# A change to a kernel

A Trainium2 kernel in Tile. Each change is traced through the code before it is run; then its result is given, and at the end why.

## The inputs

From the reference program:

~~~python
D_MODEL = 1024
BATCH = 1
SEQ = 1024
DEPTH = 2
CHUNK = 64
N_LEFT_CHUNKS = 8
BAND = (N_LEFT_CHUNKS + 1) * CHUNK
HEAD_DIM = 64
N_HEADS_A = 8
N_HEADS_B = 8
A_W = N_HEADS_A * HEAD_DIM
B_W = N_HEADS_B * HEAD_DIM
MIX_W = A_W + B_W
REL_CLIP = 256
Q_BLOCK = 128
LRU_WIDTH = D_MODEL
LRU_BLOCKS = 4
LRU_BLOCK_W = LRU_WIDTH // LRU_BLOCKS
CONV_WIDTH = 4
LRU_C = 8.0
D_FF = -(-(8 * D_MODEL) // (3 * 256)) * 256
RMS_EPS = 1e-6
N_ATTN_LAYERS = (DEPTH + 1) // 2
N_REC_LAYERS = DEPTH // 2
kernel_name = "hybrid_chunked_sb_rglru_trunk"
_drawn_inputs = setup_inputs
def setup_inputs(seed: int = 0) -> dict:
    key = jax.random.key(seed)
    ks = jax.random.split(key, 24)
    f32 = jnp.float32
    def nrm(k, shape, fan_in):
        return jax.random.normal(k, shape, f32) * (fan_in ** -0.5)
    def gain(k, shape):
        return 1.0 + 0.05 * jax.random.normal(k, shape, f32)
    u = jax.random.uniform(ks[12], (N_REC_LAYERS, LRU_WIDTH), f32, 0.9, 0.999)
    base = u ** (1.0 / LRU_C)
    lam = jnp.log(base) - jnp.log1p(-base)
    return {
        'x': jax.random.normal(ks[0], (BATCH, SEQ, D_MODEL), f32),
        'attn_w_in': nrm(ks[1], (N_ATTN_LAYERS, D_MODEL, 3 * MIX_W), D_MODEL),
        'attn_rel_bias': 0.2 * jax.random.normal(ks[2], (N_ATTN_LAYERS, N_HEADS_A, 2 * REL_CLIP + 1), f32),
        'attn_w_out': nrm(ks[3], (N_ATTN_LAYERS, MIX_W, D_MODEL), MIX_W),
        'rg_w_in': nrm(ks[4], (N_REC_LAYERS, D_MODEL, 2 * LRU_WIDTH), D_MODEL),
        'rg_conv_w': nrm(ks[5], (N_REC_LAYERS, CONV_WIDTH, 1, LRU_WIDTH), CONV_WIDTH),
        'rg_conv_b': 0.01 * jax.random.normal(ks[6], (N_REC_LAYERS, LRU_WIDTH), f32),
        'rg_w_a': nrm(ks[7], (N_REC_LAYERS, LRU_BLOCKS, LRU_BLOCK_W, LRU_BLOCK_W), LRU_BLOCK_W),
        'rg_b_a': 0.01 * jax.random.normal(ks[8], (N_REC_LAYERS, LRU_BLOCKS, LRU_BLOCK_W), f32),
        'rg_w_i': nrm(ks[9], (N_REC_LAYERS, LRU_BLOCKS, LRU_BLOCK_W, LRU_BLOCK_W), LRU_BLOCK_W),
        'rg_b_i': 0.01 * jax.random.normal(ks[10], (N_REC_LAYERS, LRU_BLOCKS, LRU_BLOCK_W), f32),
        'rg_lambda': lam,
        'rg_w_out': nrm(ks[11], (N_REC_LAYERS, LRU_WIDTH, D_MODEL), LRU_WIDTH),
        'norm_mix_pre': gain(ks[13], (DEPTH, D_MODEL)),
        'norm_mix_post': gain(ks[14], (DEPTH, D_MODEL)),
        'norm_ffn_pre': gain(ks[15], (DEPTH, D_MODEL)),
        'norm_ffn_post': gain(ks[16], (DEPTH, D_MODEL)),
        'ffn_w_gate': nrm(ks[17], (DEPTH, D_MODEL, D_FF), D_MODEL),
        'ffn_w_up': nrm(ks[18], (DEPTH, D_MODEL, D_FF), D_MODEL),
        'ffn_w_down': nrm(ks[19], (DEPTH, D_FF, D_MODEL), D_FF),
    }
def setup_inputs(seed=0):
    import zlib
    import numpy as np
    out = dict(_drawn_inputs(seed))
    spreads = {}
    factors = {'rg_b_a': 50.485, 'rg_b_i': 28.122}
    for name, (base, spread) in spreads.items():
        noise = np.random.default_rng([zlib.crc32(name.encode()), seed]).standard_normal(out[name].shape)
        drawn = base * np.exp(spread * noise) if base else spread * noise
        out[name] = __import__('jax').numpy.asarray(drawn.astype(out[name].dtype))
    for name, factor in factors.items():
        out[name] = (out[name] * factor).astype(out[name].dtype)
    return out
~~~

## The kernel

This version passes the check below. Parts that the changes do not touch are left out, as marked.

~~~python
from contextlib import ExitStack, contextmanager, nullcontext
import concourse.bass as bass
import concourse.tile as tile
from concourse import mybir
from concourse.masks import make_identity
from concourse._compat import with_exitstack
F32 = mybir.dt.float32
F32R = mybir.dt.float32r
BF16 = mybir.dt.bfloat16
AF = mybir.ActivationFunctionType
ALU = mybir.AluOpType
PSUM = bass.MemoryType.PSUM
P = 128
S = 1024
D = 1024
KT = D // P
HALF = 512
NT = S // P
FF = 2816
# ... lines 20 to 25 stand in the diff
    r, a = t
    o = [2 * a * P + k * P + 64 * r for k in range(2)]
    return [(slice(64 * k, 64 * k + 64), x[o[k]:o[k] + 64, :]) for k in range(2)]
class HiddenT:
    def __init__(self, trunk, pool):
        self.nc = trunk.nc
        self.half = [tuple(pool.tile([P, KT, HALF], F32R, tag="hT", bufs=4, name=trunk.uid("hT"))
                           for _ in range(2)) for _ in range(2)]
    def take(self, t, pst, scratch, pool):
        nc = self.nc
        if isinstance(t, tuple):
            r, a = t
            hh, hl = (h.rearrange("p k (a t r i) -> p k a t r i", a=2, t=2, r=2)[:, :, a % 2, :, r, :]
                      for h in self.half[a // 2])
            pst = [ps.rearrange("p a (t i) -> p a t i", t=2) for ps in pst]
        else:
            tok = slice((t % 4) * P, (t % 4) * P + P)
            hh, hl = (h[:, :, tok] for h in self.half[t // 4])
        for q, ps in enumerate(pst):
            hi = hh[:, 4 * q:4 * q + 4]
            self.last = nc.scalar.copy(hi, ps).ins
            nc.vector.tensor_tensor(hl[:, 4 * q:4 * q + 4], ps, hi.bitcast(F32), op=ALU.subtract)
class HiddenS:
    GROUPS = ((0, 2), (2, 1), (3, 4))
    def __init__(self, trunk, pool, tf=("tf", 1)):
        self.nc, self.uid, self.tf = trunk.nc, trunk.uid, tf
        self.g = [[pool.tile([P, n, 4, 512], F32R, tag=f"b{i}{z}", name=trunk.uid("hS"))
                   for z in range(2)] for i, (_, n) in enumerate(self.GROUPS)]
    def op(self, i, z, kt, cols):
        for (i0, n), g in zip(self.GROUPS, self.g):
            if i0 <= i < i0 + n:
                return g[z][:, i - i0, kt, cols]
    def take(self, t, pst, scratch, pool):
        nc = self.nc
        hf = scratch.rearrange("p (q a b) -> p q a b", q=2, a=4)
        for q, ps in enumerate(pst):
            nc.scalar.copy(hf[:, q], ps)
        lo, hi = slice(0, 64), slice(64, P)
        b11, b12, b21, b22 = hf[:, 0, :, lo], hf[:, 0, :, hi], hf[:, 1, :, lo], hf[:, 1, :, hi]
        tf = pool.tile([P, 4, 4, 64], F32, tag=self.tf[0], bufs=self.tf[1], name=self.uid("tf"))
        sub = lambda o, x, y: nc.vector.tensor_tensor(o, x, y, op=ALU.subtract)
        sub(tf[:, 0], b12, b11)
        sub(tf[:, 2], b22, b12)
        sub(tf[:, 1], b22, tf[:, 0])
        sub(tf[:, 3], b21, tf[:, 1])
        cols = slice(64 * t, 64 * t + 64)
# ... lines 72 to 77 stand in the diff
        nc = self.nc
        self.const = ctx.enter_context(tc.tile_pool(name="const", bufs=1))
        self.main = ctx.enter_context(tc.tile_pool(name="main", bufs=1))
        self.dram = ctx.enter_context(
            tc.tile_pool(name="dram", bufs=1, space=bass.MemoryType.DRAM))
        c = self.const
        self.ident = c.tile([P, P], F32, name="ident")
        make_identity(nc, self.ident)
        self.neghalf = c.tile([P, 1], F32, name="neghalf")
        nc.vector.memset(self.neghalf, -0.5)
        self.zero = c.tile([P, 1], F32, name="zero")
# ... lines 89 to 94 left out
    def pool(self, name, side="left"):
        with self.tc.tile_pool(name=name, bufs=1, side=side, reuse_waits="tile") as p:
            yield p
    def uid(self, s):
        self.n += 1
        return f"{s}{self.n}"
    def split(self, src, a, b, gain=None):
        nc, m = self.nc, self.main
        raw = m.tile([P, 1024], F32, tag="raw", bufs=3, name=self.uid("raw"))
        nc.sync.dma_start(raw.rearrange("p (a b) -> p a b", a=a), src)
        if gain is not None:
            v = raw.rearrange("p (a b) -> p a b", a=a)
            nc.vector.tensor_tensor(v, v, gain.rearrange("p (a o) -> p a o", o=1).to_broadcast([P, a, b]),
                                    op=ALU.mult)
        hi = m.tile([P, 1024], F32R, tag="w", bufs=8, name=self.uid("whi"))
        lo = m.tile([P, 1024], F32R, tag="w", bufs=8, name=self.uid("wlo"))
        nc.scalar.copy(hi, raw)
        nc.vector.tensor_tensor(lo, raw, hi.bitcast(F32), op=ALU.subtract)
        return (hi.rearrange("p (a b) -> p a b", a=a),
                lo.rearrange("p (a b) -> p a b", a=a))
# ... lines 115 to 118 left out
        for kt in range(KT):
# ... lines 120 to 122 left out
    def rstd(self, pool, parts, junk):
        nc = self.nc
        rs = pool.tile([P, 1], F32, tag="rs", bufs=4, name=self.uid("rs"))
        ss = [pool.tile([P, 1], F32, tag="ss", bufs=4, name=self.uid("ss")) for _ in parts]
        for p, o in zip(parts, ss):
            nc.scalar.activation(junk, p, AF.Square, accum_out=o)
        if len(parts) == 2:
            nc.gpsimd.tensor_tensor(ss[0], ss[0], ss[1], op=ALU.add)
        nc.gpsimd.tensor_scalar(rs, ss[0], 1.0 / D, EPS, op0=ALU.mult, op1=ALU.add)
        nc.gpsimd.tensor_tensor(rs, rs, self.neghalf, op=ALU.pow)
        return rs
    def gain(self, pool, tag, vec, bufs=1):
# ... lines 135 to 137 left out
    def load(self, dst, src):
        if self.mark is None:
            return self.nc.sync.dma_start(dst, src)
        with self.tc.issue_after(self.mark):
            return self.nc.sync.dma_start(dst, src)
    def pre_norm(self, pool, x, h, g, sink, t, psum):
        nc = self.nc
        rs = self.rstd(pool, [x], h)
        if g is None:
            nc.scalar.activation(h, x, AF.Copy, scale=rs)
        else:
            nc.vector.scalar_tensor_tensor(h, x, rs, g, op0=ALU.mult, op1=ALU.mult)
        pst = []
        for q in range(2):
            ps = psum()
            for j in range(4):
                kt = 4 * q + j
                nc.tensor.transpose(ps[:, j * P:(j + 1) * P], h[:, kt * P:(kt + 1) * P], self.ident)
            pst.append(ps.rearrange("p (a b) -> p a b", a=4))
        sink.take(t, pst, h, pool)
    def post_norm(self, ms, mg, x_src, x_dst, t, gpost, sink, pool):
        nc = self.nc
        x = pool.tile([P, D], F32, tag="nx", bufs=2, name=self.uid("x"))
        for d, s in rows(t, x_src):
            self.load(x[d, :], s)
        junk = pool.tile([P, D // len(ms)], BF16, tag="junk", bufs=1, name=self.uid("junk"))
        if mg is ms[0][1]:
            rs = self.rstd(pool, [m for _, m in ms], junk)
        for c, m in ms:
            nc.vector.tensor_tensor(mg[:, c], m, gpost[:, c], op=ALU.mult)
        if mg is not ms[0][1]:
            rs = self.rstd(pool, [m for _, m in ms], junk)
        nc.vector.scalar_tensor_tensor(x, mg, rs, x, op0=ALU.mult, op1=ALU.add)
        for k, (d, s) in enumerate(rows(t, x_dst)):
# ... lines 172 to 191 stand in the diff
        tt(a11, a22, a11, op=ALU.subtract)
        split("S2", a11)
        split("S3", a21)
        split("S1", a22)
        tt(a12, a12, a11, op=ALU.subtract)
        split("S4", a12)
        return q
    def product(self, ps, a, hS, i, cols, first, last):
        for kt in range(4):
            bh, bl = hS.op(i, 0, kt, cols), hS.op(i, 1, kt, cols)
# ... lines 202 to 262 stand in the diff
                        nc.sync.dma_start(qk[g][i], o[i])
                    return
                for p, vt in zip((2 * (g - 8), 2 * (g - 8) + 1), o):
                    if p >= 4:
                        nc.vector.tensor_copy(vl[:, p - 4, :], vt[:, P - 1::P])
                        d = st("vd")
                        nc.vector.tensor_tensor(d[:, 1:S], vt[:, 0:S - 1], vt[:, 1:S], op=ALU.subtract)
                        nc.scalar.activation(d[:, 0:1], vt[:, 0:1], AF.Copy, scale=-1.0)
                        vt = d
                    n = st("vn")
                    for b in range(2):
                        ps = self.psum_t()
                        for j in range(4):
                            t = 4 * b + j
                            nc.tensor.transpose(ps[:, j * P:(j + 1) * P], vt[:, t * P:(t + 1) * P], self.ident)
# ... lines 278 to 313 stand in the diff
                    return main.tile([P, S], F32, tag="raw", bufs=3, name=self.uid(name))
                return ap.tile([P, S], F32, tag="qkv", bufs=6, name=self.uid(name))
            q, k, v = tile("q"), tile("k"), tile("v")
            nc.sync.dma_start(q, qk[p][0])
            nc.sync.dma_start(k, qk[p][1])
            nc.sync.dma_start(v, vn[p])
            bias = [None, None]
            if p < 4:
                for h in range(2):
                    b = ap.tile([P, 640], F32, tag="bias", bufs=4, name=self.uid("bias"))
                    nc.sync.dma_start(b, bias_t[2 * p + h])
                    nc.gpsimd.tensor_scalar(b, b, -1.0, 1.0, op0=ALU.mult, op1=ALU.mult)
                    nc.gpsimd.memset(b[0:64, 576:640], BIG)
                    nc.gpsimd.memset(b[64:P, 0:64], BIG)
                    bias[h] = b
# ... lines 329 to 432 stand in the diff
        def act(kt, t0, n, pool, bufs, tag="act"):
            a = pool.tile([P, 384], F32, tag=tag, bufs=bufs, name=self.uid("act"))[:, :n * P]
            nc.sync.dma_start(a, aT[kt][:, t0 * P:(t0 + n) * P])
            return a
        def matmuls(ps, passes, first, last):
            for n in range(2):
                for i, (x, y) in enumerate(passes):
                    nc.tensor.matmul(ps[n], x, y[:, n, :], start=first and i == 0,
                                     stop=last and i == len(passes) - 1)
        def norm(t, ps):
            mg = ap.tile([P, D], F32, tag="mg", bufs=3, name=self.uid("mg"))
            ms = [(slice(i * 512, (i + 1) * 512), p) for i, p in enumerate(ps)]
            self.post_norm(ms, mg, x_src, x_dst, t, gpost, sink, ap)
        gpost = None
        for t0 in (0, 3):
            pst = [[self.psum() for _ in range(2)] for _ in range(3)]
            for kt in kts:
                pool, bufs = (self.apool, 1) if t0 == 0 and kt == kts[0] else (ap, 3)
                a = act(kt, t0, 3, pool, bufs)
                wh, wl = self.split(wv[kt], 2, 512)
                ah, al = (pool.tile([P, 384], F32R, tag=n, bufs=bufs, name=self.uid(n)) for n in ("ah", "al"))
                nc.scalar.copy(ah, a)
                nc.vector.tensor_tensor(al, a, ah.bitcast(F32), op=ALU.subtract)
                for t in range(3):
                    tok = slice(t * P, (t + 1) * P)
                    matmuls(pst[t], [(ah[:, tok], wh), (ah[:, tok], wl), (al[:, tok], wh)],
                            kt == kts[0], kt == kts[-1])
            if gpost is None:
# ... lines 461 to 463 left out
        rows, acts = [], []
        for i, kt in enumerate(kts):
            raw = self.main.tile([P, 2, 512], F32, tag="w", bufs=8, name=self.uid("raw"))
# ... lines 467 to 474 left out
    def gate_up(self, ap, hS, wg, wu, gain, gO):
        nc = self.nc
        def load(w, j, tags, after=None):
            a = []
            for k in range(2):
                raw = self.main.tile([P, 4, 256], F32, tag="raw", bufs=3, name=self.uid("raw"))
                src = w[k * 512:(k + 1) * 512, j * 256:(j + 1) * 256].rearrange("(k p) c -> p k c", p=P)
# ... lines 482 to 486 left out
            a11, a21 = a[0][:, :, 0:P], a[0][:, :, P:256]
            a12, a22 = a[1][:, :, 0:P], a[1][:, :, P:256]
# ... lines 489 to 492 left out
            def split(n, src):
                t = q[n]
                self.last = nc.scalar.copy(t[:, 0], src).ins
                nc.vector.tensor_tensor(t[:, 1], src, t[:, 0].bitcast(F32), op=ALU.subtract)
# ... lines 497 to 509 left out
        def product(ps, a, i, cols):
            for kt in range(4):
                bh, bl = hS.op(i, 0, kt, cols), hS.op(i, 1, kt, cols)
                nc.tensor.matmul(ps, a[:, 0, kt, :], bh, start=kt == 0, stop=False)
                nc.tensor.matmul(ps, a[:, 0, kt, :], bl, start=False, stop=False)
                nc.tensor.matmul(ps, a[:, 1, kt, :], bh, start=False, stop=kt == 3)
            return ps
        tt = nc.vector.tensor_tensor
        def blocks():
            return [ap.tile([P, 512], F32, tag="c", bufs=11, name=self.uid("c")) for _ in range(4)]
        def strassen(c, q, cols):
            s1, u2, u3, c22 = c
            def new():
                return self.psum()[:, :cols.stop - cols.start]
# ... lines 524 to 533 left out
        full, early, late = slice(0, 512), slice(0, 256), slice(256, 512)
# ... lines 535 to 564 left out
        nc, io = self.nc, self.io
# ... lines 566 to 570 left out
        def split(pool, tag, bufs, src):
            t = pool.tile([P, 2, 512], F32R, tag=tag, bufs=bufs, name=self.uid("o"))
            nc.scalar.copy(t[:, 0], src)
            tt(t[:, 1], src, t[:, 0].bitcast(F32), op=ALU.subtract)
            return t
# ... lines 576 to 579 left out
        def product(operands, first=0):
            ps = [self.psum() for _ in range(4)]
            js = [*range(first, NP), *range(first)]
            for j in js:
                a, b = operands(j)
                for t in range(4):
                    tok = slice(t * P, (t + 1) * P)
                    matmuls(ps[t], (a[:, 0, tok], a[:, 1, tok]), b, j == js[0], j == js[-1])
            return ps
        main = self.main
# ... lines 590 to 599 left out
                def fetch(name, j, src=None):
                    r = main.tile([P, 2, 512], F32, tag="raw", bufs=3, name=self.uid("raw"))
                    self.mark = nc.sync.dma_start(r[:, 0], gO[name][j]).ins
                    if src is not None:
                        nc.sync.dma_start(r[:, 1], src)
                    return r[:, 0], r[:, 1]
# ... lines 606 to 652 left out
                    r = main.tile([P, 2, 512], F32, tag="raw", bufs=3, name=self.uid("raw"))
# ... lines 654 to 661 left out
                        r = main.tile([P, 2, 512], F32, tag="raw", bufs=3, name=self.uid("raw"))
# ... lines 663 to 680 left out
    def recurrent(self, ap, hT, yT):
        nc, io = self.nc, self.io
        w_in = io["rg_w_in"]
        ys = []
        cols = ap.tile([P, KT, 8], F32, name="cols")
# ... lines 686 to 692 left out
        nc.scalar.activation(e1, e1, AF.Exp, scale=-1.0)
        nc.scalar.activation(l1, e1, AF.Ln, bias=1.0)
# ... lines 695 to 699 left out
        psum = self.psum
# ... lines 701 to 705 left out
        self.last = None
        def tmp(z):
            return ap.tile([P, S], F32, tag="ri", bufs=5, name=self.uid("ri"))
        xcs = {}
        def xr(cs):
# ... lines 711 to 714 left out
            for half in range(2):
                for c in cs:
# ... lines 717 to 726 left out
                    nc.scalar.activation(xc[:, hs], ps, AF.Identity,
                                         scale=cols[:, c, 3:4], bias=cols[:, c, 4:5])
# ... lines 729 to 739 left out
        def gates(b):
            raw = self.split(io["rg_w_ai"][b].rearrange("z (k p) j -> p (z k) j", p=P), 4, 256)
            wh, wl = raw
            ri = {}
            for jt in range(2):
                c = 2 * b + jt
                js = slice(jt * P, (jt + 1) * P)
                for z in range(2):
                    o = tmp(z)
                    for half in range(2):
                        hs = slice(half * HALF, (half + 1) * HALF)
# ... lines 751 to 766 left out
            for jt in range(2):
# ... lines 768 to 774 left out
                nc.vector.tensor_tensor_scan(a2, a, i, 0.0, op0=ALU.mult, op1=ALU.add)
                ys.append(a2)
        def gp(c):
            w = w_load(c * P)
            for half in range(2):
                hs = slice(half * HALF, (half + 1) * HALF)
                ps = psum()
                self.proj_T(ps, w, slice(0, P), hT, half)
                t = ap.tile([P, 512], F32, tag="gt", bufs=1, name=self.uid("gt"))
                act(t, ps, AF.Gelu_apprx_tanh)
                nc.vector.tensor_tensor(ys[c][:, hs], ys[c][:, hs], t, op=ALU.mult)
# ... lines 786 to 792 left out
        xr([7])
        gp(0); gp(1)
        gates(3)
        for c in range(2, 8):
            gp(c)
    def run(self, out, stop=None):
        io, tc, nc, ctx = self.io, self.tc, self.nc, self.ctx
        x = io["x"]
        oT = [self.dram.tile([P, S], F32, name=f"oT{p}") for p in range(8)]
        yT = [self.dram.tile([P, S], F32, name=f"yT{c}") for c in range(KT)]
        xs = [self.dram.tile([S, D], F32, name=f"xs{i}") for i in range(3)] + [out]
# ... lines 804 to 818 stand in the diff
            gO["A12"] = self.dram.tile([P, NF // 2, 512], F32, name=f"gA12_{l}")
            with pool(f"f{l}") as ap:
                self.gate_up(ap, hS, io["ffn_w_gate"][l], io["ffn_w_up"][l], self.gcol[:, l], gO)
            return gO
        self.apool = ctx.enter_context(tc.tile_pool(name="first", bufs=1, side="right", reuse_waits="tile"))
        nc.sync.dma_start(self.gcol, io["gcol"])
        with pool("s0") as sp:
            hS = HiddenS(self, sp)
            with pool("o0", "right") as ap:
                self.out_product(ap, oT,
                                 io["attn_w_out"], x, xs[0], io["norm_mix_post"][0],
                                 hS, [4, 5, 6, 7, 0, 1, 2, 3])
            if stop == 0:
                return
            gO = ffn(0, hS)
        with ExitStack() as c:
            sinks = []
            @contextmanager
            def sink():
                sinks.append(HiddenT(self, c.enter_context(pool("h1", "right"))))
# ... lines 839 to 844 left out
        with pool("s1") as sp:
            hS = HiddenS(self, sp)
            with pool("o2", "right") as ap:
                self.out_product(ap, yT,
                                 io["rg_w_out"], xs[1], xs[2], io["norm_mix_post"][1],
                                 hS, list(range(KT)))
            if stop == 2:
                return
            gO = ffn(1, hS)
        self.down(1, gO, xs[2], xs[3], nullcontext)
# ... lines 855 to 864 left out
    at = lambda c: np.arange(c, c + P)
    cols = [np.concatenate([at(128 * p), at(512 + 128 * p)]) for p in range(4)]
# ... lines 867 to 878 left out
def kernel(**inputs):
# ... lines 880 to 884 left out
    arrays, io = {}, {}
    for name, a in layout(inputs).items():
        arrays[f"in_{name}_dram"] = a
        io[name] = nc.dram_tensor(f"in_{name}_dram", a.shape, _mybir.dt.from_np(a.dtype), kind="ExternalInput").ap()
# ... lines 889 to 893 left out
~~~

## The check

Each version is built for the chip and then run in the instruction-level simulator with its race detector on. The run must end, and the outputs must be finite and agree with the reference within bounds. A version can fail by a data race, a semaphore race, a deadlock, NaN or inf, wrong values, a read of memory that it has not written, or a refusal by the build. The simulator fills memory that was never written with NaN and refuses most reads of bytes that still belong to an earlier tile. Tile gives a tile its slot at its first write; tiles of one tag take their slots in the order in which the code first writes them, while other ready work may be reordered; a deadlock over slots is found when the kernel is built.

## Change 1, to the kernel above

~~~diff
--- before.py
+++ after.py
@@ -20,6 +20,7 @@
 NF = FF // P
 EPS = 1e-6
 BIG = 1e30
+FULL = slice(0, 512)
 def rows(t, x):
     if not isinstance(t, tuple):
         return [(slice(0, P), x[t * P:(t + 1) * P, :])]
@@ -72,6 +73,45 @@
         for src, (h, l) in zip((hf[:, :, :, lo], hf[:, 1:2, :, hi], tf), self.g):
             self.last = nc.scalar.copy(h[:, :, :, cols], src).ins
             sub(l[:, :, :, cols], src, h[:, :, :, cols].bitcast(F32))
+class HiddenH:
+    op = HiddenS.op
+    GROUPS = HiddenS.GROUPS
+    def __init__(self, trunk, pool):
+        self.nc = trunk.nc
+        self.g = [[pool.tile([P, n, 4, 512], F32R, tag=f"b{i}{z}", name=trunk.uid("hS"))
+                   for z in range(2)] for i, (_, n) in enumerate(self.GROUPS)]
+        self.f = {}
+    def take(self, t, ps, new):
+        nc = self.nc
+        cols = slice((t % 4) * P, (t % 4) * P + P)
+        cast = nc.scalar.copy
+        view = lambda x: x.rearrange("p (q a b) -> p q a b", q=2, a=4)
+        def sub(o, x, y, eng=nc.vector):
+            eng.tensor_tensor(o, x, y, op=ALU.subtract)
+        if t < 4:
+            f = self.f[t] = view(new())
+            h, l = self.g[0]
+            for q in range(2):
+                hi = h[:, q, :, cols]
+                cast(hi, ps[q])
+                nc.vector.tensor_copy(f[:, q], ps[q])
+                sub(l[:, q, :, cols], ps[q], hi.bitcast(F32))
+            return
+        b12, b22 = ps
+        f, e = self.f[t - 4], view(new())
+        h, l = self.g[2]
+        cast(e[:, 1], b12)
+        sub(f[:, 0], b12, f[:, 0])
+        sub(e[:, 1], b22, e[:, 1])
+        sub(e[:, 0], b22, f[:, 0])
+        sub(f[:, 1], f[:, 1], e[:, 0], nc.gpsimd)
+        hi = self.g[1][0][:, 0, :, cols]
+        cast(hi, b22)
+        sub(self.g[1][1][:, 0, :, cols], b22, hi.bitcast(F32))
+        for src, i, eng in ((e, slice(1, 3), nc.vector), (f, slice(0, 4, 3), nc.gpsimd)):
+            hi = h[:, i, :, cols]
+            cast(hi, src)
+            sub(l[:, i, :, cols], src, hi.bitcast(F32), eng)
 class Trunk:
     def __init__(self, ctx, tc, io):
         self.ctx, self.tc, self.nc, self.io = ctx, tc, tc.nc, io
@@ -172,20 +212,23 @@
             (nc.scalar if k and sink is None else nc.sync).dma_start(s, x[d, :])
         if sink is not None:
             self.pre_norm(pool, x, mg, None, sink, t, self.psum_t)
-    def left_operands(self, raw, tags):
+    NAMES = ("A11", "A12", "S2", "S3", "S1", "S4", "A22")
+    def left_operands(self, raw, tags, q=None):
         nc = self.nc
         a11, a21 = raw[0][:, :, 0:P], raw[0][:, :, P:256]
         a12, a22 = raw[1][:, :, 0:P], raw[1][:, :, P:256]
-        q = {}
-        for name, (pool, tag, bufs) in zip(("A11", "A12", "S2", "S3", "S1", "S4", "A22"), tags):
+        there = q is not None
+        q = q or {}
+        for name, (pool, tag, bufs) in zip(self.NAMES[len(q):], tags):
             q[name] = pool.tile([P, 2, 4, P], F32R, tag=tag, bufs=bufs, name=self.uid("q"))
         def split(n, src):
             t = q[n]
             self.last = nc.scalar.copy(t[:, 0], src).ins
             nc.vector.tensor_tensor(t[:, 1], src, t[:, 0].bitcast(F32), op=ALU.subtract)
         tt = nc.vector.tensor_tensor
-        split("A11", a11)
-        split("A12", a12)
+        if not there:
+            split("A11", a11)
+            split("A12", a12)
         split("A22", a22)
         tt(a22, a21, a22, op=ALU.add)
         tt(a21, a11, a21, op=ALU.subtract)
@@ -202,61 +245,69 @@
             for n, (x, y) in enumerate(((a[:, 0, kt, :], bh), (a[:, 0, kt, :], bl), (a[:, 1, kt, :], bh))):
                 self.nc.tensor.matmul(ps, x, y, start=first and kt == 0 and n == 0,
                                       stop=kt == 3 and n == 2, skip_group_check=True)
-    def chain(self, pool, q, hS, cols, out, scale):
-        nc = self.nc
-        n = cols.stop - cols.start
-        stt = nc.vector.scalar_tensor_tensor
+    def head(self, pool, q, hS, out, scale):
+        nc = self.nc
+        x, z = self.psum(), self.psum()
+        self.product(x, q["A11"], hS, 0, FULL, True, False)
+        s1 = pool.tile([P, 512], F32, tag="s", bufs=3, name=self.uid("s"))
+        nc.scalar.activation(s1, x, AF.Copy, scale=scale)
+        self.product(z, q["A12"], hS, 1, FULL, True, True)
+        nc.vector.scalar_tensor_tensor(out[0], z, scale, s1, op0=ALU.mult, op1=ALU.add)
+        return x
+    def body(self, pool, q, hS, out, scale, x):
+        nc = self.nc
         def tmp():
-            return pool.tile([P, 512], F32, tag="s", bufs=3, name=self.uid("s"))[:, :n]
-        x, y, z = (self.psum()[:, :n] for _ in range(3))
-        view = lambda v: v.rearrange("p (t i) -> p t i", i=64)
-        self.product(x, q["A11"], hS, 0, cols, True, False)
-        s1 = tmp()
-        nc.scalar.activation(s1, x, AF.Copy, scale=scale)
-        self.flush()
-        self.product(z, q["A12"], hS, 1, cols, True, True)
-        stt(out[0], view(z), scale, view(s1), op0=ALU.mult, op1=ALU.add)
-        self.product(x, q["S2"], hS, 4, cols, False, False)
+            return pool.tile([P, 512], F32, tag="s", bufs=3, name=self.uid("s"))
+        self.product(x, q["S2"], hS, 4, FULL, False, False)
         u2 = tmp()
         nc.scalar.copy(u2, x)
-        self.product(y, q["S3"], hS, 5, cols, True, False)
-        self.product(x, q["S1"], hS, 3, cols, False, False)
+        y = self.psum()
+        self.product(y, q["S3"], hS, 5, FULL, True, False)
+        self.product(x, q["S1"], hS, 3, FULL, False, False)
         v = tmp()
         nc.scalar.copy(v, x)
-        nc.vector.tensor_tensor(out[3], view(y), view(v), op=ALU.add)
+        nc.vector.tensor_tensor(out[3], y, v, op=ALU.add)
         def rest():
-            self.product(x, q["S4"], hS, 2, cols, False, True)
-            nc.scalar.activation(out[1], view(x), AF.Copy, scale=scale)
-            self.product(y, q["A22"], hS, 6, cols, False, True)
-            nc.vector.tensor_tensor(out[2], view(y), view(u2), op=ALU.add)
+            self.product(x, q["S4"], hS, 2, FULL, False, True)
+            nc.scalar.activation(out[1], x, AF.Copy, scale=scale)
+            self.product(y, q["A22"], hS, 6, FULL, False, True)
+            nc.vector.tensor_tensor(out[2], y, u2, op=ALU.add)
         self.pending = rest
     def flush(self):
         if self.pending is not None:
             self.pending()
         self.pending = None
     def attention_in(self, x_src, w_in, qk, vn, vl, hp):
-        nc, tc = self.nc, self.tc
+        nc = self.nc
         with self.pool("atin") as ap:
             main = self.main
-            hS = HiddenS(self, hp, ("w2", 6))
-            tags = [(main, "w", 8), (ap, "w2", 6)]
-            mixed = [tags[i] for i in (0, 1, 0, 1, 0, 0, 1)]
-            def weights(g, tags=mixed):
-                raw = []
+            hS = HiddenH(self, hp)
+            w, w2 = (main, "w", 8), (ap, "w2", 6)
+            def raw(shape):
+                return main.tile(shape, F32, tag="raw", bufs=3, name=self.uid("raw"))
+            def first_two(g):
+                r = raw([P, 2, 4, P])
+                q = {}
+                for k, n in enumerate(self.NAMES[:2]):
+                    nc.sync.dma_start(r[:, k], w_in[g, k][:, :, 0:P])
+                    t = q[n] = main.tile([P, 2, 4, P], F32R, tag="w", bufs=8, name=self.uid("q"))
+                    nc.scalar.copy(t[:, 0], r[:, k])
+                    nc.vector.tensor_tensor(t[:, 1], r[:, k], t[:, 0].bitcast(F32), op=ALU.subtract)
+                return q
+            def weights(g, tags, q=None):
+                rs = []
                 for k in range(2):
-                    r = main.tile([P, 4, 256], F32, tag="raw", bufs=3, name=self.uid("raw"))
+                    r = raw([P, 4, 256])
                     nc.sync.dma_start(r, w_in[g, k])
-                    raw.append(r)
-                return self.left_operands(raw, tags)
+                    rs.append(r)
+                return self.left_operands(rs, tags, q)
             def st(name):
                 return ap.tile([P, S], F32, tag="st", bufs=5, name=self.uid(name))
-            def halves(t, cols):
-                v = t.rearrange("p (t r i) -> p t r i", t=NT, r=2)
-                t0, t1 = cols.start // 64, cols.stop // 64
-                return v[:, t0:t1, 0], v[:, t0:t1, 1]
-            def group(g, q, cols, o):
-                out = [*halves(o[0], cols), *halves(o[1], cols)]
-                self.chain(ap, q, hS, cols, out, -0.125 if g < 8 else 1.0)
+            def blocks():
+                o = [st("o"), st("o")]
+                return o, [o[i][:, c * 512:c * 512 + 512] for i in range(2) for c in range(2)]
+            def scale(g):
+                return -0.125 if g < 8 else 1.0
             def done(g, o):
                 if g < 8:
                     for i in range(2):
@@ -278,36 +329,60 @@
                         (nc.scalar.copy if b else nc.vector.tensor_copy)(n[:, b * 512:b * 512 + 512], ps)
                     nc.sync.dma_start(vn[p], n)
             order = [4, 10, 5, 6, 11, 7, 8, 0, 1, 9, 2, 3]
+            early = order[:2]
+            g = None
+            def new():
+                return ap.tile([P, D], F32, tag="w2", bufs=6, name=self.uid("f"))
             xt = []
             for t in range(NT):
                 x = st("x0")
                 nc.sync.dma_start(x, x_src[t * P:(t + 1) * P, :])
-                xt.append(x)
                 if t == 0:
                     g = self.gain(ap, "w2", self.io["norm_mix_pre"][0], 6)
-                    q0 = weights(order[0], tags[:1] * 7)
+                xt.append(x)
+            heads = {}
             for t, x in enumerate(xt):
-                h = ap.tile([P, D], F32, tag="w2", bufs=6, name=self.uid("h0"))
-                self.pre_norm(ap, x, h, g, hS, t, self.psum_t)
-            o = [[st("o"), st("o")] for _ in range(2)]
+                junk = ap.tile([P, D], BF16, tag="s", bufs=3, name=self.uid("junk"))
+                rs = self.rstd(ap, [x], junk)
+                nc.gpsimd.tensor_tensor(x, x, g, op=ALU.mult)
+                dg = ap.tile([P, P], F32, tag="dg", bufs=1, name=self.uid("dg"))
+                nc.vector.tensor_scalar(dg, self.ident, rs, None, op0=ALU.mult)
+                ps = []
+                for k in range(2):
+                    b = self.psum_t()
+                    for j in range(4):
+                        kt = 4 * k + j
+                        nc.tensor.matmul(b[:, j * P:(j + 1) * P], x[:, kt * P:(kt + 1) * P], dg,
+                                         start=True, stop=True)
+                    ps.append(b.rearrange("p (a b) -> p a b", a=4))
+                hS.take(t, ps, new)
+                if t in (0, 2):
+                    n = early[t // 2]
+                    heads[n] = first_two(n)
             self.pending = None
-            full, early, late = slice(0, 512), slice(0, 256), slice(256, 512)
-            group(order[0], q0, early, o[0])
-            q1 = weights(order[1])
-            group(order[1], q1, early, o[1])
-            group(order[0], q0, late, o[0])
-            group(order[1], q1, late, o[1])
-            done(order[0], o[0])
-            last = (order[1], o[1])
-            for g in order[2:]:
-                o = [st("o"), st("o")]
-                group(g, weights(g), full, o)
-                done(*last)
-                last = (g, o)
+            held = {}
+            for n in early:
+                o, out = blocks()
+                held[n] = heads[n], o, out, self.head(ap, heads[n], hS, out, scale(n))
+            last = None
+            for m, n in enumerate(order):
+                if n in held:
+                    q, o, out, x = held[n]
+                    weights(n, [w, w, w, w2, w] if m == 0 else [w2, w, w2, w2, w], q)
+                    self.flush()
+                else:
+                    o, out = blocks()
+                    q = weights(n, [w, w2, w, w2, w, w, w2])
+                    x = self.head(ap, q, hS, out, scale(n))
+                    self.flush()
+                if last is not None:
+                    done(*last)
+                self.body(ap, q, hS, out, scale(n), x)
+                last = (n, o)
             self.flush()
             done(*last)
-    def attention_core(self, qk, vn, vl, bias_t, o_dst, ap):
-        nc, main = self.nc, self.main
+    def attention_core(self, qk, vn, vl, bias_t, o_dst, ap, pp):
+        nc, main, tc = self.nc, self.main, self.tc
         def fetch(p, first):
             def tile(name):
                 if first:
@@ -329,104 +404,131 @@
             return q, k, v.rearrange("p (t c) -> p t c", t=NT), bias
         def span(p, i):
             return (max(0, i - 4) if p < 4 else 0), i + 1
-        def scores(p, io, i):
+        rows = [slice(0, 64), slice(64, P)]
+        self.run_of = None
+        def run(jobs):
+            after = self.run_of
+            with tc.issue_after(after) if after else nullcontext():
+                for job in jobs:
+                    self.run_of = job().ins
+        def scores(p, io, i, spare):
             q, k, v, bias = io
             k0, k1 = span(p, i)
             n = (k1 - k0) * P
-            n_c = 1 if n <= 512 else 2
-            w = n // n_c
-            rows = [slice(0, 64), slice(64, P)]
-            pr = [main.tile([P, 1024], F32, tag="w", bufs=8, name=self.uid("pr")) for _ in range(2)]
-            if p < 4:
-                mn = [[ap.tile([P, 1], F32, tag="mn", bufs=16, name=self.uid("mn")) for _ in range(n_c)]
-                      for _ in range(2)]
-                sm = [ap.tile([P, 1], F32, tag="sm", bufs=8, name=self.uid("sm")) for _ in range(2)]
-            for c in range(n_c):
-                ks = slice(k0 * P + c * w, k0 * P + c * w + w)
-                cs = slice(c * w, c * w + w)
-                sc = [self.psum()[:, :w] for _ in range(2)]
-                for h in range(2):
-                    nc.tensor.matmul(sc[h], q[rows[h], i * P:(i + 1) * P], k[rows[h], ks], start=True, stop=True)
-                for h in range(2):
-                    if p < 4:
-                        off = 640 - n + c * w
-                        nc.vector.tensor_tensor_reduce(
-                            pr[h][:, cs], sc[h], bias[h][:, off:off + w], 1.0, 3e38,
-                            op0=ALU.add, op1=ALU.min, accum_out=mn[h][c])
-                    else:
-                        nc.scalar.activation(pr[h][:, cs], sc[h], AF.Sigmoid)
+            pr = [ap.tile([P, 1024], F32, tag="pr", bufs=4, name=self.uid("pr")) if spare else
+                  main.tile([P, 1024], F32, tag="w", bufs=8, name=self.uid("pr")) for _ in range(2)]
+            sc = [pp.tile([P, 1024], F32, tag="sc", bufs=2, name=self.uid("sc")) for _ in range(2)]
+            def score(h, c):
+                e = min(c + 512, n)
+                return lambda: nc.tensor.matmul(sc[h][:, c:e], q[rows[h], i * P:(i + 1) * P],
+                                                k[rows[h], k0 * P + c:k0 * P + e], start=True, stop=True)
+            run([score(h, c) for c in range(0, n, 512) for h in range(2)])
             for h in range(2):
-                r = pr[h][:, :n]
+                r, c = pr[h][:, :n], sc[h][:, :n]
                 if p < 4:
-                    if n_c == 2:
-                        nc.vector.tensor_tensor(mn[h][0], mn[h][0], mn[h][1], op=ALU.min)
-                    nc.scalar.activation(r, r, AF.Exp, bias=mn[h][0], scale=-1.0, accum_out=sm[h])
-                    nc.vector.reciprocal(sm[h], sm[h])
-                    nc.gpsimd.tensor_scalar(r, r, sm[h], 1.0, op0=ALU.mult, op1=ALU.mult)
+                    mn, sm = (ap.tile([P, 1], F32, tag=t, bufs=12, name=self.uid(t)) for t in ("mn", "sm"))
+                    nc.vector.tensor_tensor_reduce(r, c, bias[h][:, 640 - n:640], 1.0, 3e38,
+                                                   op0=ALU.add, op1=ALU.min, accum_out=mn)
+                    nc.scalar.activation(r, r, AF.Exp, bias=mn, scale=-1.0, accum_out=sm)
+                    nc.vector.reciprocal(sm, sm)
+                    nc.gpsimd.tensor_scalar(r, r, sm, 1.0, op0=ALU.mult, op1=ALU.mult)
                 else:
+                    nc.scalar.activation(r, c, AF.Sigmoid)
                     nc.gpsimd.affine_select(r[:, n - P:n], r[:, n - P:n], pattern=[[-1, P]],
                                             compare_op=ALU.is_gt, fill=1.0, base=0, channel_multiplier=1)
                     nc.vector.tensor_tensor_scan(r[:, ::-1], r[:, ::-1], self.zero.to_broadcast([P, n]),
                                                  1.0, op0=ALU.mult, op1=ALU.add)
             return pr
-        turn = [0]
-        def mix(p, io, i0, pr, ob):
-            v = io[2]
+        def batches(p, i0):
             (a0, a1), (b0, b1) = span(p, i0), span(p, i0 + 1)
-            both = range(b0, a1)
+            banks = [[(i, kb, h) for h in range(2) for i in range(2)] for kb in range(b0, a1)]
             edges = [(0, kb) for kb in range(a0, b0)] + [(1, kb) for kb in range(a1, b1)]
-            batches = [[(i, kb, h) for h in range(2) for i in range(2)] for kb in both]
-            batches.append([(i, kb, h) for i, kb in edges for h in range(2)])
-            ops = self.psum()[:, :256]
-            for n, batch in enumerate(batches):
-                tr = self.psum_t()
-                pt = ap.tile([P, 512], F32, tag="pt", bufs=4, name=self.uid("pt"))
-                for j, (i, kb, h) in enumerate(batch):
-                    o = (kb - (a0, b0)[i]) * P
-                    nc.tensor.transpose(tr[:, j * P:(j + 1) * P], pr[i][h][:, o:o + P], self.ident)
-                w = len(batch) * P
-                turn[0] += 1
-                if p < 4 and turn[0] % 2:
-                    nc.vector.tensor_copy(pt[:, :w], tr[:, :w])
+            banks.append([(i, kb, h) for i, kb in edges for h in range(2)])
+            n = -(-len(banks) // 3)
+            cut = [len(banks) * k // n for k in range(n + 1)]
+            return [banks[a:b] for a, b in zip(cut, cut[1:])], len(banks) - 1
+        def turn(p, pr, i0, batch):
+            starts = span(p, i0)[0], span(p, i0 + 1)[0]
+            tr = pp.tile([P, 1536], F32, tag="tr", bufs=1, name=self.uid("tr"))
+            pt = ap.tile([P, 1536], F32, tag="pt", bufs=3, name=self.uid("pt"))
+            def job(b, j, i, kb, h):
+                o = (kb - starts[i]) * P
+                return lambda: nc.tensor.transpose(tr[:, b * 512 + j * P:b * 512 + j * P + P],
+                                                   pr[i][h][:, o:o + P], self.ident)
+            run([job(b, j, *blk) for b, bank in enumerate(batch) for j, blk in enumerate(bank)])
+            ends = [b * 512 + len(bank) * P for b, bank in enumerate(batch)]
+            if p >= 4 or len(batch) < 2:
+                cut = [(0, ends[min(1, len(ends) - 1)], nc.scalar.copy)]
+                if len(ends) == 3:
+                    cut.append((1024, ends[2], nc.scalar.copy))
+            else:
+                cut = [(0, 512, nc.vector.tensor_copy), (512, ends[-1], nc.scalar.copy)]
+            for a, b, copy in cut:
+                copy(pt[:, a:b], tr[:, a:b])
+            return pt
+        def values(p, v, ops, batch, pt, first, last):
+            jobs = []
+            for b, bank in enumerate(batch):
+                o = b * 512
+                if not (last and b == len(batch) - 1):
+                    jobs += [(bank[0][1], h, slice(0, 256), pt[:, o + h * 256:o + h * 256 + 256])
+                             for h in range(2)]
                 else:
-                    nc.scalar.copy(pt[:, :w], tr[:, :w])
-                if n < len(both):
-                    jobs = [(batch[0][1], h, slice(0, 256), pt[:, h * 256:h * 256 + 256]) for h in range(2)]
-                else:
-                    jobs = [(kb, h, slice(i * P, i * P + P), pt[:, j * P:j * P + P])
-                            for j, (i, kb, h) in enumerate(batch)]
-                for kb, h, cols, rhs in jobs:
-                    hs = slice(h * 64, h * 64 + 64)
-                    nc.tensor.matmul(ops[hs, cols], v[:, kb, hs], rhs, start=n == 0,
-                                     stop=n == len(batches) - 1, skip_group_check=True)
+                    jobs += [(kb, h, slice(i * P, i * P + P), pt[:, o + j * P:o + j * P + P])
+                             for j, (i, kb, h) in enumerate(bank)]
+            def job(n, kb, h, cols, rhs):
+                hs = rows[h]
+                return lambda: nc.tensor.matmul(ops[hs, cols], v[:, kb, hs], rhs, start=first and n < 2,
+                                                stop=last and n >= len(jobs) - 4, skip_group_check=True)
+            run([job(n, *j) for n, j in enumerate(jobs)])
+        steps = [(p, i0) for p in (4, 5, 6, 7, 0, 1, 2, 3) for i0 in range(0, NT, 2)]
+        ios = {4: fetch(4, True)}
+        pr = {}
+        def ahead(s, i):
+            if s >= len(steps):
+                return
+            p, i0 = steps[s]
+            if i0 == 0 and i == 0 and p != 4:
+                ios[p] = fetch(p, False)
+            pr.setdefault(s, []).append(scores(p, ios[p], i0 + i, s % 3 == 2 or s >= len(steps) - 3))
+        for s in range(2):
             for i in range(2):
-                o = ob[:, (i0 + i) * P % 512:(i0 + i) * P % 512 + P]
-                if p < 4:
-                    if i == 0:
-                        nc.scalar.copy(ob[:, i0 * P % 512:i0 * P % 512 + 256], ops)
-                else:
+                ahead(s, i)
+        waiting = None
+        ob = o_bank = None
+        def finish(p, i0, ops, ob):
+            if p < 4:
+                nc.scalar.copy(ob[:, i0 * P % 512:i0 * P % 512 + 256], ops)
+            else:
+                for i in range(2):
+                    o = ob[:, (i0 + i) * P % 512:(i0 + i) * P % 512 + P]
                     nc.scalar.activation(o, ops[:, i * P:i * P + P], AF.Identity,
                                          bias=vl[:, p - 4, i0 + i:i0 + i + 1])
             if i0 % 4 == 2:
                 nc.sync.dma_start(o_dst[p][:, (i0 // 4) * 512:(i0 // 4) * 512 + 512], ob)
-        seq = [4, 5, 6, 7, 0, 1, 2, 3]
-        ios = {4: fetch(4, True)}
-        held = None
-        for m, p in enumerate(seq):
-            for i0 in range(0, NT, 2):
-                pr = [scores(p, ios[p], i0 + i) for i in range(2)]
-                if held is not None:
-                    mix(*held)
-                if i0 == 0 and m < 7:
-                    ios[seq[m + 1]] = fetch(seq[m + 1], False)
-                if i0 % 4 == 0:
-                    ob = ap.tile([P, 512], F32, tag="ob", bufs=2, name=self.uid("ob"))
-                held = (p, ios[p], i0, pr, ob)
-        mix(*held)
+        for s, (p, i0) in enumerate(steps):
+            if i0 % 4 == 0:
+                ob = ap.tile([P, 512], F32, tag="ob", bufs=2, name=self.uid("ob"))
+                o_bank = pp.tile([P, 512], F32, tag="o", bufs=1, name=self.uid("pso"))
+            ops = o_bank[:, i0 * P % 512:i0 * P % 512 + 256]
+            bs, _ = batches(p, i0)
+            for b, batch in enumerate(bs):
+                pt = turn(p, pr[s], i0, batch)
+                if waiting is not None:
+                    waiting()
+                if b == 0:
+                    ahead(s + 2, 0)
+                if b == len(bs) - 1:
+                    ahead(s + 2, 1)
+                def waiting(b=b, batch=batch, pt=pt, p=p, i0=i0, ops=ops, ob=ob, n=len(bs)):
+                    values(p, ios[p][2], ops, batch, pt, b == 0, b == n - 1)
+                    if b == n - 1:
+                        finish(p, i0, ops, ob)
+        waiting()
     def psum(self):
-        return self.pp.tile([P, 512], F32, tag="mm", bufs=6, name=self.uid("ps"))
+        return self.pp.tile([P, 512], F32, tag="mm", bufs=self.banks[0], name=self.uid("ps"))
     def psum_t(self):
-        return self.pp.tile([P, 512], F32, tag="tr", bufs=2, name=self.uid("pst"))
+        return self.pp.tile([P, 512], F32, tag="tr", bufs=self.banks[1], name=self.uid("pst"))
     def out_product(self, ap, aT, w, x_src, x_dst, gpost_v, sink, kts):
         nc = self.nc
         wv = [w[kt * P:(kt + 1) * P, :].rearrange("p (a b) -> p a b", a=2) for kt in range(KT)]
@@ -804,15 +906,17 @@
         if stop is not None:
             xs[stop] = out
         pool = self.pool
-        self.pp = ctx.enter_context(tc.tile_pool(name="pp", bufs=1, space=PSUM, reuse_waits="tile"))
         ctx.enter_context(tc.tile_pool(name="edge", bufs=1, side="right")).tile([P, 16], F32, name="edge")
         qk = [[self.dram.tile([P, S], F32, name=f"qk{p}_{i}") for i in range(2)] for p in range(8)]
         vn = [self.dram.tile([P, S], F32, name=f"vn{p}") for p in range(8)]
         vl = self.const.tile([P, 4, NT], F32, name="vl")
-        with pool("h0", "right") as hp:
+        with pool("h0", "right") as hp, tc.tile_pool(name="pin", bufs=1, space=PSUM, reuse_waits="tile") as self.pp:
+            self.banks = 5, 3
             self.attention_in(x, io["attn_w_in"], qk, vn, vl, hp)
-        with pool("core", "right") as cp:
-            self.attention_core(qk, vn, vl, io["bias_t"], oT, cp)
+        with pool("core", "right") as cp, tc.tile_pool(name="pcore", bufs=1, space=PSUM, reuse_waits="tile") as pc:
+            self.attention_core(qk, vn, vl, io["bias_t"], oT, cp, pc)
+        self.banks = 6, 2
+        self.pp = ctx.enter_context(tc.tile_pool(name="pp", bufs=1, space=PSUM, reuse_waits="tile"))
         def ffn(l, hS):
             gO = {n: [self.dram.tile([P, 512], F32, name=f"g{n}_{l}_{j}") for j in range(NF // 2)]
                   for n in ("A11", "S2", "S3", "S1", "A22", "S4")}
~~~

### Trace

1. The hunks in order.
 - `FULL`, and a new `HiddenH` sink that writes `b{i}{z}` tiles by sequence half, with f/e scratch in tag `w2`.
 - `left_operands` takes an optional partly filled `q`.
 - `chain` becomes `head` and `body` (PSUM tag `mm`, SBUF tag `s`).
 - `attention_in`: new `first_two`, `weights`, `blocks`; the norm folded into a matmul by `dg`; head/body loop (tags `w`, `w2`, `st`, `raw`, `dg`).
 - `attention_core`: PSUM pool `pcore` with tags `sc`, `tr`, `o`; `run` chaining with `issue_after`; SBUF tag `pr`, larger `pt`; lookahead of two steps.
 - `psum`/`psum_t` take bank counts; `run` opens three PSUM pools in turn.

2. PSUM space. `pin`: 5 + 3 = 8 banks. `pcore`: `sc` is [P,1024] fp32 = 4 KiB = 2 banks, times 2 = 4; `tr` is 6 KiB = 3 banks; `o` is 1; total 8. `pp`: 6 + 2 = 8. The Trainium skill gives 8 banks of 2 KiB per partition, so each pool fits exactly.

3. Does `HiddenH.take` form the same operands? For t < 4, f = [b11, b21], written to group 0 as operands 0 and 1. For t >= 4: `sub(f[:, 0], b12, f[:, 0])` is T1 = b12−b11; `e[:, 1]` becomes b22−b12; `e[:, 0]` = b22−T1; `f[:, 1]` = b21−e0. Targets `slice(1, 3)` take e0, e1, and `slice(0, 4, 3)` take T1 and b21−e0. The old `tf` indices 0..3 held T1, b22−T1, b22−b12, b21−T2: identical. The GpSimd calls read and write only SBUF (f, e, h, l), and each VectorE call has one PSUM input.

4. The new transpose: `matmul(b, x, dg)` gives x.T @ diag(rs), that is x[t, feature]·rs[t], after x was multiplied by g in place. The four matmuls per bank each have `start=True` on disjoint columns; a later start clears bits but not data, and none of them accumulates later. Values stand.

5. Slots in `attention_in`. `w2` has 6: g, f0..f3, e4 make six; e5 takes a slot released by take(4). `w` has 8: two heads take 4, and for m = 0 the tags `[w, w, w, w2, w]` add 4, giving 8. For m = 1, two more `w` come after the heads' A11/A12 are read by `head`. `mm` has 5: x0, x1 held, z0, z1 released, y0; enough. `st` has 5: at m = 2, the two tiles of group 10, o[0] of the new group, then vd and vn make 5; the new o[1] is first written in `body`, after `done`. No cycle is found there.

6. `left_operands` with `q` given: `self.NAMES[len(q):]` starts at S2 and five tags follow, matching S2, S3, S1, S4, A22. `q = q or {}` keeps the same non-empty dict. A11 and A12 were written by `first_two`. Closed.

7. `attention_core` ordering. `run` reads `after = self.run_of`, and each job in it gets an edge to the last PE instruction of the previous run. So every run on TensorE follows the last job of the run before it in code order. Slot waits must therefore agree with this order.

8. Probability slots. `scores` takes four tiles per step (two i, two h). `spare` is `s % 3 == 2 or s >= len(steps) - 3`; there are 8 × 4 = 32 steps, so the second clause holds for s = 29, 30, 31. `pr` has 4 slots, one step; `w` has 8, two steps.
 First trips: s = 0, 1 fill `w`, and s = 2 takes `pr`. `ahead(3)` runs in step 1 and reuses the slots of s = 0, whose transposes are already issued. Middle: s = 5 takes `pr` in step 3, after the transposes of s = 2. The three-step ring works.

9. Does the end fit this ring? s = 29 has 29 % 3 = 2, so it fills all four `pr` slots during step 27. s = 30 would by the ring take `w`, but `30 >= 29` sends it to `pr`. Its scores are called in step 28 (p = 3, i0 = 0). There `batches` gives one shared bank (kb 0) and one edge bank, n = 1, so one batch: `turn(28)`, `waiting()`, `ahead(30, 0)`, `ahead(30, 1)`, all before `turn(29)`.

10. Following that on TensorE. `ahead(30, 0)` (i = 4, n = 640) writes both `sc` slots. Its `tensor_tensor_reduce(r, c, ...)` is the first write of a `pr` tile of step 30, and all four slots belong to step 29. The last readers of those are the `nc.tensor.transpose(... pr[i][h] ...)` jobs of `turn(29)`. Then `ahead(30, 1)` (i = 5, n = 640) needs the `sc` slots, which the blocked reduces have yet to read. And `turn(29)`'s jobs carry an edge to the last matmul of `ahead(30, 1)`.

11. Could anything break the loop? `waiting()` of step 28 runs in step 29 after `turn(29)` and frees no `pr`. `w` slots of s = 27 are free, but the tag chosen is `pr`. The `sc` tag has only two slots, both held by (30, 0). The edge from `issue_after` prevents the scheduler lifting the transposes. The cycle is: reduce(30,0) → release of pr(29) → turn(29) → matmuls(30,1) → release of sc(30,0) → reduce(30,0). It holds on every schedule.

12. Remaining places. `qkv` has 6 slots for two live heads, with p = 4 in `raw`; fetch of p = 7 comes in step 10, after p = 5's last values in step 8. `bias` has four slots, two heads, likewise free in time. `o`: its bank changes every two steps. The new `o` tile is first written by `values` after `finish` of the previous bank. No earlier stop appears.

13. Weighing: arithmetic, space and `attention_in` hold; the tail clause of `spare` forms a slot cycle that is independent of timing. Slots are settled at build, so the forecast is a deadlock found there, before any values are computed.

Verdict before the run: it deadlocks (chance of passing: 6 in 100).

### Result

The version deadlocked.

~~~text
DeadlockException: Deadlock detected!
Tile sc838_4289 (needed by I-4291, InstMatmult from kernel.py::423) is waiting for a slot of tag 'sc' of pool 'pcore' (bufs=2); all of that tag's slots are held by sc830_4269, sc831_4270.
Tile pr828_4267 (needed by I-4277, InstCustomDveAnt from kernel.py::430) is waiting for a slot of tag 'pr' of pool 'core' (bufs=4); all of that tag's slots are held by pr806_4189, pr807_4190, pr816_4227, pr817_4228.
Tile raw929_4708 (needed by I-4709, InstDMACopy from kernel.py::144) is waiting for a slot of tag 'raw' of pool 'main' (bufs=3); all of that tag's slots are held by raw911_4618, raw917_4648, raw923_4678.
Tile whi912_4620 (needed by I-4622, InstTensorCopy from kernel.py::151) is waiting for a slot of tag 'w' of pool 'main' (bufs=8); all of that tag's slots are held by whi888_4500, whi894_4530, whi900_4560, whi906_4590, wlo889_4501, wlo895_4531, wlo901_4561, wlo907_4591.
If the tiles on a line above must be live at the same time, raise bufs= for their tag or give some of them another tag.
  line 994, in kernel: with _tile.TileContext(nc, schedule_with_timeline_sim=True) as tc:
~~~

## Trying a fix

Steps 9 to 11 found this fault. `pr828` belongs to step 30 and waits on step 29's `pr806`, `pr807`, `pr816`, `pr817`; `sc838` waits on `sc830`, `sc831`. Step 30 must use `w`, as the ring provides; the `raw` and `w` lines are later out-product prefetches.

~~~diff
--- before.py
+++ after.py
@@ -491,5 +491,5 @@
             if i0 == 0 and i == 0 and p != 4:
                 ios[p] = fetch(p, False)
-            pr.setdefault(s, []).append(scores(p, ios[p], i0 + i, s % 3 == 2 or s >= len(steps) - 3))
+            pr.setdefault(s, []).append(scores(p, ios[p], i0 + i, s % 3 == 2))
         for s in range(2):
             for i in range(2):
~~~

Steps 30 and 31 now take the `w` slots of steps 27 and 28, whose transposes are traced before those scores, so the three-step ring holds to the end. Slot counts and space stay as built. The out-product's `w` tiles come later in code order, so they queue behind. The remaining risk is a race or a wrong value that the deadlock hid; none shows in the printed lines. Chance of passing: 85 in 100.

The patched version passed the check.

The patched version passed with only the tail clause removed, so that clause closed the loop, together with the `issue_after` edges and the two `sc` slots, which stay; it was not run on a chip. The patch cures the fault and adds no ordering edge. It gives up the tail's use of `pr` for steps 30 and 31, so the `w` slots go to later tiles only after those steps. "Step 30 must use `w`" is too strong: more `pr` slots are another place to mend, if SBUF has room for them.

## Why change 1 failed

The rule comes from the code and the message: a slot must be freed by work that the code's own ordering edges, together with its data and slot waits, do not put behind the waiter. Before the change, all probability tiles took tag `w` with `bufs=8`, room for two steps of four tiles. `scores` ran one step ahead of `mix`, and no `issue_after` edge tied the transposes to later score matmuls.

On a chip. The build stops while the instructions are being ordered, so no program exists and nothing reaches a chip.

The trace in hindsight. Steps 8 to 11 decided it, and the run bears them out. Recounted: 32 steps, four `pr` tiles per step, n = 640 for i = 4 and 5, one batch in step 28. In step 3 the clause that each VectorE call has one PSUM input is false, since the `sub` that writes `l` from `e` has none. It is at most one per call, and the conclusion stands. The failing build stopped before any values were computed; the patched version keeps `HiddenH` and the diagonal matmul of steps 3 and 4 and passes. The lines for `raw` and `w` were not foreseen, and are likely consequences. The `w2` count of step 5 rested on left-out lines, the body of `gain`, whose signature is printed; it does not touch the verdict.

To carry over. When a change adds lookahead with instruction-order edges and picks a tile's tag by step index, recount the live slots at the end of the sequence as well as in its steady ring, and check that the reader which frees a slot is not ordered behind the writer waiting for it.
